# A change to a kernel

A Trainium2 kernel in Tile. Each change is traced through the code before it is run; then its result is given, and at the end why.

## The inputs

From the reference program:

~~~python
D_MODEL = 1024
BATCH = 1
SEQ = 1024
DEPTH = 1
GLA_HEADS = 4
GLA_KEY_DIM = D_MODEL // 2
GLA_VALUE_DIM = D_MODEL
GLA_HEAD_K = GLA_KEY_DIM // GLA_HEADS
GLA_HEAD_V = GLA_VALUE_DIM // GLA_HEADS
GATE_RANK = 16
GATE_NORMALIZER = 16.0
CHUNK = 64
POOL_GROUPS = 4
POOL_WIDTH = D_MODEL // 2
POOL_GROUP_W = POOL_WIDTH // POOL_GROUPS
POOL_OUT_GROUP_W = D_MODEL // POOL_GROUPS
POOL_WINDOWS = (2, 4, 8, 16)
N_BRANCHES = 2
D_FF = -(-8 * D_MODEL // (3 * 256)) * 256
IN_WIDTH = 2 * GLA_KEY_DIM + 2 * GLA_VALUE_DIM + 2 * GATE_RANK + POOL_WIDTH + N_BRANCHES * D_MODEL
EPS = 1e-6
ML_HEADS = 4
ML_QK = 64
ML_V = 128
ML_CONV = 4
ML_CHUNK = 64
MLA_HEADS = 8
MLA_NOPE = 64
MLA_ROPE = 32
MLA_V = 64
MLA_Q_RANK = 256
MLA_KV_RANK = 128
ROPE_THETA = 10000.0
Q_BLOCK = 128
D_FF_2 = 4 * D_MODEL
ML_WIDTH = ML_HEADS * ML_V
MLA_WIDTH = MLA_HEADS * MLA_V
MIX_WIDTH = ML_WIDTH + MLA_WIDTH
QK_COLS = 2 * ML_HEADS * ML_QK
GATE_COLS = 2 * ML_HEADS
_drawn_inputs = setup_inputs
def setup_inputs(seed=0):
    out = dict(first_inputs(seed))
    for name, value in second_inputs(seed + 1).items():
        if name != "x":
            out[name + "_2"] = value
    return out
def setup_inputs(seed=0):
    import zlib
    import numpy as np
    out = dict(_drawn_inputs(seed))
    spreads = {}
    factors = {'b_decay_fwd': 3.6,
     'b_decay_bwd': 3.493,
     'conv_b_2': 23.009,
     'q_norm_2': 6.955,
     'kv_norm_2': 4.3,
     'ml_head_norm_2': 8.0}
    for name, (base, spread) in spreads.items():
        noise = np.random.default_rng([zlib.crc32(name.encode()), seed]).standard_normal(out[name].shape)
        drawn = base * np.exp(spread * noise) if base else spread * noise
        out[name] = jnp.asarray(drawn.astype(out[name].dtype))
    for name, factor in factors.items():
        out[name] = (out[name] * factor).astype(out[name].dtype)
    return out
~~~

## The kernel

This version passes the check below. Parts that the changes do not touch are left out, as marked.

~~~python
from contextlib import ExitStack
import numpy as np
import concourse.bass as bass
import concourse.tile as tile
from concourse import mybir
from concourse._compat import with_exitstack
from concourse.masks import make_identity
F32 = mybir.dt.float32
F32R = mybir.dt.float32r
BF16 = mybir.dt.bfloat16
I32 = mybir.dt.int32
AF = mybir.ActivationFunctionType
ALU = mybir.AluOpType
AX = mybir.AxisListType
PSUM = bass.MemoryType.PSUM
DRAM = bass.MemoryType.DRAM
P = 128
S = 1024
D = 1024
NT = S // P
KD = D // P
HALF = 512
EPS = 1e-6
# ... lines 24 to 30 stand in the diff
FF = 2816
FF2 = 4096
@with_exitstack
def tile_blocks(ctx, tc, A, out):
    nc = tc.nc
    act, dve, pool, pe, dma = nc.scalar, nc.vector, nc.gpsimd, nc.tensor, nc.sync
    def open_pool(es, name, bufs=1, **kw):
        return es.enter_context(tc.tile_pool(name=name, bufs=bufs, reuse_waits="tile", **kw))
    uid = [0]
    def nm(base):
        uid[0] += 1
        return f"{base}{uid[0]}"
    def f(ap):
        return ap.bitcast(F32)
    const = ctx.enter_context(tc.tile_pool(name="const", bufs=1))
    up = ctx.enter_context(tc.tile_pool(name="up", bufs=1))
# ... lines 47 to 50 left out
    def open_w(nraw=0):
        es = ExitStack()
        W.update(b=open_pool(es, nm("wb")), nraw=nraw, es=es, turn=[])
    def w_either(shape, dtype, n):
        if not W["turn"]:
            W["turn"] = [0, 1, 1, 0]
        return (W["b"] if W["turn"].pop(0) else wa).tile(shape, dtype, tag="w", name=nm(n), bufs=3)
# ... lines 58 to 67 left out
    ident = const.tile([P, P], F32, name="ident")
    make_identity(nc, ident)
    mhalf = const.tile([P, 8], F32, name="mhalf")
    pool.memset(mhalf, -0.5)
    def split(hl_hi, hl_lo, src):
        act.copy(out=hl_hi, in_=src)
        dve.tensor_sub(out=hl_lo, in0=src, in1=hl_hi)
# ... lines 75 to 85 left out
    def wview(w, k0, kn, c0, cn):
        return w[k0 * P:(k0 + kn) * P, c0:c0 + cn].rearrange("(k p) n -> p k n", p=P)
# ... lines 88 to 100 left out
    def panel(src, c0):
        return load_w([wview(src, 0, KD, c0, P)], KD)
    def fm_psum(w, X, half):
        ps = psum_big("psf")
        mm3(ps, [((w[:, 0, k], w[:, 1, k]), act_k(X, k, half)) for k in range(KD)])
        return ps
    def tok_weights(src, segs, a=4, place=None):
        return [load_w([wview(src, a * kg, a, c0, cn) for c0, cn in segs], a, place) for kg in range(KD // a)]
    def tok_psum(ps, X, t, ws):
        a = KD // len(ws)
        mm3(ps, [(act_tok(X, k, t), (ws[k // a][:, 0, k % a, :], ws[k // a][:, 1, k % a, :])) for k in range(KD)])
    def rstd_of(ss, n, width, out, tmp):
        dve.tensor_scalar(out=tmp, in0=ss, scalar1=1.0 / n, scalar2=EPS, op0=ALU.mult, op1=ALU.add)
        pool.tensor_tensor(out=out, in0=tmp, in1=mhalf[:, 0:width], op=ALU.pow)
    def norm_rows(tp, x, g, dst, junk):
        st = tp.tile([P, 4], F32, tag="st", name=nm("st"), bufs=4)
        act.activation(out=junk, in_=x, func=AF.Square, accum_out=st[:, 0:1])
        rstd_of(st[:, 0:1], D, 1, st[:, 2:3], st[:, 1:2])
        dve.scalar_tensor_tensor(out=dst, in0=x, scalar=st[:, 2:3], in1=g, op0=ALU.mult, op1=ALU.mult)
    def norm_add(tp, x, g, res, cuts=1, eng=pool):
        st = tp.tile([P, 4], F32, tag="st", name=nm("st"), bufs=4)
        xg = tp.tile([P, D], F32, tag="xn", name=nm("xg"), bufs=2)
        n = D // cuts
        cc = [slice(i * n, (i + 1) * n) for i in range(cuts)]
        for i, c in enumerate(cc):
            junk = tp.tile([P, D], BF16, tag="junk", name=nm("junk"), bufs=1)
            act.activation(out=junk[:, c], in_=x[:, c], func=AF.Square, accum_out=st[:, i:i + 1])
            eng.tensor_mul(out=xg[:, c], in0=x[:, c], in1=g[:, c])
        if cuts > 1:
            dve.tensor_add(out=st[:, 0:1], in0=st[:, 0:1], in1=st[:, 1:2])
        rstd_of(st[:, 0:1], D, 1, st[:, 2:3], st[:, 3:4])
        for c in cc:
            dve.scalar_tensor_tensor(out=res[:, c], in0=xg[:, c], scalar=st[:, 2:3], in1=res[:, c], op0=ALU.mult, op1=ALU.add)
            yield c
    def to_fm(pst, tag, xn, X, t):
        half, o = t // 4, (t % 4) * P
        for g in range(2):
            ps = pst.tile([P, 4, P], F32, tag=tag, name=nm("pt"))
            for j in range(4):
                k = 4 * g + j
                pe.transpose(ps[:, j, :], xn[:, k * P:(k + 1) * P], ident)
            d = X[g][half]
            split(d[:, :, 0, o:o + P], d[:, :, 1, o:o + P], ps)
    def bcast_row(tp_, src, n, tag, bufs=1):
        t = tp_.tile([P, n], F32, tag=tag, name=nm(tag), bufs=bufs)
        dma.dma_start(out=t, in_=src.partition_broadcast(P))
# ... lines 147 to 176 left out
        dma.dma_start(out=xt, in_=x_tok[t * P:(t + 1) * P, :])
# ... lines 178 to 181 left out
    def proj_v_tile(h, ws, t):
        if t == 0:
            v_un[h] = up.tile([P, NT, 2, 256], F32R, tag="u", name=nm("v"), bufs=6)
# ... lines 185 to 194 left out
    wlr_raw = za.tile([P, KD, 32], F32, name="wlr_raw")
    wlr = za.tile([P, 2, KD, 3, 32], F32R, name="wlr")
# ... lines 197 to 200 left out
    def decay_weights():
        for i, n in enumerate(("b_decay_fwd", "b_decay_bwd")):
            dma.dma_start(out=bdec[:, i, :], in_=A[n][0].rearrange("(h p) -> p h", p=P))
        dma.dma_start(out=wlr_raw, in_=wview(w_in, 0, KD, 3072, 32))
        for i in range(3):
            act.copy(out=wlr[:, 0, :, i], in_=wlr_raw)
# ... lines 207 to 213 left out
    for t in range(NT):
        xt = xts.pop(t)
        if t + 3 < NT:
# ... lines 217 to 223 left out
        if t % 4 == 3:
            hf = t // 4
            c = slice(hf * HALF, (hf + 1) * HALF)
            ps = ps0.tile([P, 512], F32, tag="z", name=nm("pl"))
            mm3(ps[0:96], [((wlr[:, 0, k].rearrange("p a b -> p (a b)"), wlr[:, 1, k].rearrange("p a b -> p (a b)")), act_k(hT, k, hf)) for k in range(KD)])
            act.copy(out=lrT[:, c], in_=ps[0:96])
            dve.tensor_sub(out=lrT[32:64, c], in0=ps[32:64], in1=lrT[32:64, c])
    act.copy(out=wst, in_=wraw)
# ... lines 232 to 234 left out
    for h0 in range(0, GH, 2):
# ... lines 236 to 238 left out
        for i, (h, d) in enumerate(items):
            e, a = e4[:, i], a4[:, i]
            for hf in range(2):
                c = slice(hf * HALF, (hf + 1) * HALF)
                ps = ps0.tile([P, 512], F32, tag="z", name=nm("psz"))
                pe.matmul(ps, wst[:, d, h * P:(h + 1) * P], lrT[:, c], start=True, stop=True)
                act.activation(out=e[:, c], in_=ps, func=AF.Abs, bias=bdec[:, d, h:h + 1])
                dve.tensor_scalar(out=a[:, c], in0=ps, scalar1=bdec[:, d, h:h + 1], scalar2=0.0, op0=ALU.add, op1=ALU.min)
        act.activation(out=e4, in_=e4, func=AF.Exp, scale=-1.0)
        act.activation(out=e4, in_=e4, func=AF.Ln, bias=1.0)
        for i, (h, d) in enumerate(items):
            e, a = e4[:, i], a4[:, i]
            pool.tensor_sub(out=a, in0=a, in1=e)
            if d == 0:
                dve.tensor_tensor_scan(out=e, data0=cmask[:, 0:S], data1=a, initial=0.0, op0=ALU.mult, op1=ALU.add)
            else:
                dve.tensor_tensor_scan(out=e[:, ::-1], data0=cmask[:, 1:S + 1][:, ::-1], data1=a[:, ::-1], initial=0.0, op0=ALU.mult, op1=ALU.add)
            dma.dma_start(out=p_scr[d, h], in_=e)
    q_t, k_t = {}, {}
    def proj_qk(h):
        for d_, c0, tag, sc in ((q_t, 0, "q", float(P) ** -0.5), (k_t, 512, "k", 1.0)):
            w = panel(w_in, c0 + h * P)
            t = ga_.tile([P, S], F32, tag=tag, name=nm(tag), bufs=2)
            for hf in range(2):
                ps = fm_psum(w, hT, hf)
                act.activation(out=t[:, hf * HALF:(hf + 1) * HALF], in_=ps, func=AF.Copy, scale=sc)
                d_[h] = t
                yield
    def proj_head(h):
        yield from proj_qk(h)
        if h > 0:
            ws = v_weights(h)
            for t in range(NT):
                proj_v_tile(h, ws, t)
                yield
    def gate_panel(i):
# ... lines 275 to 277 left out
        for hf in range(2):
            ps = fm_psum(w, hT, hf)
            tt = ga_.tile([P, HALF], F32, tag="tg", name=nm("tg"), bufs=2)
            act.activation(out=tt, in_=ps, func=AF.Tanh, scale=0.5)
# ... lines 282 to 293 left out
        for _ in proj_head(h):
# ... lines 295 to 301 left out
        dma.dma_start(out=pv, in_=p_scr[d, h][:, c])
# ... lines 303 to 337 left out
        ps = psm.tile([P, 512], F32, tag="tr", name=nm("pk"))
# ... lines 339 to 356 left out
    def gla_group(i):
# ... lines 358 to 363 left out
        for j in ((0, 1) if d == 0 else (1, 0)):
            t = 2 * g + j
            v = v_un[h][:, t]
            S_prev, st = state.get((h, d), (None, None))
            sc = psm.tile([P, 512], F32, tag="sc", name=nm("sc"))
# ... lines 369 to 380 left out
            if d == 1:
                s_ = gp.tile([P, P], F32, tag="sb", name=nm("sb"), bufs=8)
# ... lines 383 to 385 left out
                if st is not None:
                    po = psm.tile([P, 512], F32, tag="o", name=nm("po"))
                    mm3(po[:, 0:256], [inter(qhl, j, st)])
                    o_ = gp.tile([P, 256], F32, tag="ob", name=nm("ob"), bufs=7)
                    act.copy(out=o_, in_=po[:, 0:256])
                    ob[h, t] = o_
            else:
                s_ = sb.pop((h, t))
                act.copy(out=s_[0:64, 64:128], in_=sc[0:64, 64:128])
                dve.copy_predicated(s_[0:64, 0:64], selu[0:64, 0:64], sc[0:64, 0:64])
                dve.copy_predicated(s_[64:128, 64:128], selu[64:128, 64:128], sc[64:128, 128:192])
                sh = gp.tile([P, 2, P], F32R, tag="sh", name=nm("sh"), bufs=2)
                act.copy(out=sh[:, 0], in_=s_)
                pool.tensor_sub(out=sh[:, 1], in0=s_, in1=sh[:, 0])
                po = psm.tile([P, 512], F32, tag="o", name=nm("po"))
                prs = [((sh[:, 0], sh[:, 1]), (v[:, 0], v[:, 1]))]
                if st is not None:
                    prs.insert(0, inter(qhl, j, st))
                mm3(po[:, 0:256], prs)
                gla_out(h, t, po, ob.pop((h, t), None))
    ostage = {}
    def gla_out(h, t, po, o_b):
        o_ = gp.tile([P, 256], F32, tag="on", name=nm("on"), bufs=2)
        if o_b is None:
            act.copy(out=o_, in_=po[:, 0:256])
        else:
            dve.tensor_add(out=o_, in0=po[:, 0:256], in1=o_b)
        st = gp.tile([P, 4], F32, tag="gst", name=nm("gst"), bufs=4)
        jk = gp.tile([P, 256], BF16, tag="gj", name=nm("gj"), bufs=1)
        act.activation(out=jk, in_=o_, func=AF.Square, accum_out=st[:, 0:1])
        rstd_of(st[:, 0:1], 256, 1, st[:, 2:3], st[:, 1:2])
        act.activation(out=o_, in_=o_, func=AF.Copy, scale=st[:, 2:3])
        ps = psm.tile([P, 512], F32, tag="tr", name=nm("pon"))
        for j in range(2):
            pe.transpose(ps[:, j * P:(j + 1) * P], o_[:, j * P:(j + 1) * P], ident)
# ... lines 421 to 423 left out
        act.copy(out=os_[:, :, (t % 2) * P:(t % 2 + 1) * P], in_=ps[:, 0:256].rearrange("p (j s) -> p j s", j=2))
# ... lines 425 to 427 left out
    for h in range(GH):
        if 0 < h < GH - 1:
            for _ in proj_head(h + 1):
                pass
        for _ in range(PANELS[h]):
            i = next(n_panels)
            for _ in (gate_panel(i) if i < 16 else r_panel(i - 16)):
                pass
        with tc.high_priority(offset=GLA_AHEAD):
# ... lines 437 to 439 left out
    ps2 = open_pool(ctx, "ps2", bufs=2, space=PSUM)
    def psum_y(n):
        return ps2.tile([P, 512], F32, tag="y", name=nm(n), bufs=2)
# ... lines 443 to 446 left out
    dma.dma_start(out=gn, in_=A["gla_norm"][0].rearrange("(k p) -> p k", p=P))
    dve.tensor_scalar(out=gn, in0=gn, scalar1=0.5, scalar2=None, op0=ALU.mult)
    psc = const.tile([P, 8], F32, name="psc")
    dma.dma_start(out=psc, in_=A["pool_scale"][0].rearrange("(k p) -> p k", p=P))
    edge = pp.tile([P, 4, 2, 8], F32, name="edge")
    dma.dma_start(out=edge, in_=A["pool_edge"].rearrange("g s e -> (g s e)").partition_broadcast(P))
    og = [[sbuf_u("og") for h in range(2)], [None, None]]
    wpr = pp.tile([P, 4, 256], F32, tag="pd", name="wpr", bufs=2)
    dma.dma_start(out=wpr, in_=A["w_pool_group"][0].rearrange("g k n -> k g n"))
    wpool = pp.tile([P, 2, 4, 256], F32R, name="wpool")
    split(wpool[:, 0], wpool[:, 1], wpr)
    def pool_group(g):
# ... lines 459 to 464 left out
        for hf in range(2):
            ps = fm_psum(w, hT, hf)
            act.copy(out=u[:, 8 + hf * HALF:8 + (hf + 1) * HALF], in_=ps)
        n = S + win - 1
        src, o = u, 8 - hw
        step = 1
        while step < win:
            n -= step
            dst = pp.tile([P, S + 16], F32, tag="pd", name=nm("pd"), bufs=2)
            dve.tensor_add(out=dst[:, 0:n], in0=src[:, o:o + n], in1=src[:, o + step:o + step + n])
            src, o = dst, 0
            step *= 2
        dve.tensor_mul(out=src[:, 0:8], in0=src[:, 0:8], in1=edge[:, g, 0, :])
        dve.tensor_mul(out=src[:, S - 8:S], in0=src[:, S - 8:S], in1=edge[:, g, 1, :])
        dve.scalar_tensor_tensor(out=src[:, 0:S], in0=src[:, 0:S], scalar=1.0 / win, in1=u[:, 8:8 + S], op0=ALU.mult, op1=ALU.subtract)
        pl = pp.tile([P, 2, S], F32R, tag="pl", name=nm("pl"), bufs=1)
        split(pl[:, 0], pl[:, 1], src[:, 0:S])
        return pl
    def pool_out(g, pl):
        for e in range(2):
# ... lines 485 to 487 left out
            pool.tensor_scalar(out=tb, in0=tb, scalar1=1.0, scalar2=psc[:, j:j + 1], op0=ALU.add, op1=ALU.mult)
            for hf in range(2):
                c = slice(hf * HALF, (hf + 1) * HALF)
                ps = psum_y("psp")
# ... lines 492 to 494 left out
    def gate_r(j):
        if j >= N_SR:
            w = panel(w_in, 2048 + j * P)
        on = tpp.tile([P, S], F32, tag="on", name=nm("on"), bufs=2)
        dma.dma_start(out=on, in_=on_scr[j * P:(j + 1) * P, :])
        for hf in range(2):
            c = slice(hf * HALF, (hf + 1) * HALF)
# ... lines 502 to 504 left out
            else:
                ps = fm_psum(w, hT, hf)
                act.activation(out=tt, in_=ps, func=AF.Tanh, scale=0.5)
                dve.scalar_tensor_tensor(out=tt, in0=tt, scalar=1.0, in1=ps, op0=ALU.add, op1=ALU.mult)
            dve.scalar_tensor_tensor(out=tt, in0=on[:, c], scalar=gn[:, j:j + 1], in1=tt, op0=ALU.mult, op1=ALU.mult)
# ... lines 510 to 522 left out
    for j in range(8):
        w = panel(A["w_branch_gla"][0], j * P)
        ta = tpp.tile([P, S], F32, tag="on", name=nm("ta"), bufs=2)
        dma.dma_start(out=ta, in_=ta_scr[j * P:(j + 1) * P, :])
        yb = ogp.tile([P, S], F32, tag="yb", name=nm("yb"), bufs=2)
        dma.dma_start(out=yb, in_=yb_scr[j * P:(j + 1) * P, :])
        for hf in range(2):
            c = slice(hf * HALF, (hf + 1) * HALF)
            ps = fm_psum(w, og, hf)
            dve.scalar_tensor_tensor(out=ta[:, c], in0=ta[:, c], scalar=1.0, in1=ps, op0=ALU.add, op1=ALU.mult)
            pool.tensor_add(out=ta[:, c], in0=ta[:, c], in1=yb[:, c])
            o_ = mg[j // 4][hf]
            act.activation(out=o_[:, j % 4, 0], in_=ta[:, c], func=AF.Copy, scale=0.5)
            dve.scalar_tensor_tensor(out=o_[:, j % 4, 1], in0=ta[:, c], scalar=0.5, in1=f(o_[:, j % 4, 0]), op0=ALU.mult, op1=ALU.subtract)
# ... lines 537 to 545 left out
    for t in range(NT):
        xt = xps[t // 4].tile([P, D], F32, tag="x1", name=nm("x1"), bufs=4)
        dma.dma_start(out=xt, in_=x_tok[t * P:(t + 1) * P, :])
        x1.append(xt)
    g_ffn = bcast_row(tpp, A["norm_ffn"], D, "gb")
    h2 = {}
    def out_proj(src, X, fn, last, ws=None):
# ... lines 553 to 556 left out
        for qd in range(2):
            ws = ws or tok_weights(src, [(qd * 256, 256)])
            for t in range(NT):
                quarter(qd, ws, t)
            ws = None
        wl = [tok_weights(src, [(qd * 256, 256)]) for qd in (2, 3)]
        stages = len(last)
        for t in range(NT + stages - 1):
            if t < NT:
                quarter(2, wl[0], t)
                quarter(3, wl[1], t)
            for k in range(stages):
                if 0 <= t - k < NT:
                    last[k](t - k)
    def add_x1(qd, t, ps):
        c = slice(qd * 256, (qd + 1) * 256)
        dve.tensor_add(out=x1[t][:, c], in0=x1[t][:, c], in1=ps)
    def to_blocks(xn, B, t):
        if t == 0:
            B.update(B11=sbuf_u("b11"), B21=sbuf_u("b21"))
        if t == 4:
            B.update(B22=sbuf_u("b22"), T=up.tile([P, KD, HALF], F32, tag="u", name=nm("T"), bufs=6))
        o = (t % 4) * P
        c = slice(o, o + P)
        for g in range(2):
            ps = ps2.tile([P, 4, P], F32, tag="tr", name=nm("pt"))
            for j in range(4):
                k = 4 * g + j
                pe.transpose(ps[:, j, :], xn[:, k * P:(k + 1) * P], ident)
# ... lines 586 to 596 left out
        dma.dma_start(out=x1_scr[t * P:(t + 1) * P, :], in_=x1[t])
# ... lines 598 to 600 left out
    dma.dma_start(out=ropec, in_=A["rope_c"])
    posi = tpp.tile([P, S], I32, tag="cy", name="posi", bufs=2)
    dma.dma_start(out=posi, in_=A["positions_2"].partition_broadcast(P))
# ... lines 604 to 606 left out
    dve.tensor_scalar(out=ang, in0=ang, scalar1=ropec[:, 0:1], scalar2=None, op0=ALU.mult)
# ... lines 608 to 615 left out
    for big in (4096.0, 1.0):
        ph = 0.0 if big > 1 else ropec[:, 1:2]
        dve.tensor_scalar(out=nn, in0=ang, scalar1=1.0 / (two_pi * big), scalar2=ph, op0=ALU.mult, op1=ALU.add)
        dve.tensor_scalar(out=nn, in0=nn, scalar1=MAGIC, scalar2=None, op0=ALU.add)
        dve.tensor_scalar(out=nn, in0=nn, scalar1=MAGIC, scalar2=None, op0=ALU.subtract)
        for c_ in (cw1, cw2, cw3):
            dve.scalar_tensor_tensor(out=ang, in0=nn, scalar=-c_ * big, in1=ang, op0=ALU.mult, op1=ALU.add)
# ... lines 623 to 625 left out
    dve.tensor_scalar(out=ang, in0=ang, scalar1=ropec[:, 3:4], scalar2=None, op0=ALU.mult)
    dve.memset(ang[0:64], 1.0)
    dma.dma_start(out=rope_scr, in_=ang)
    out_proj(A["w_out"][0], mg, add_x1, (norm_x1, lambda t: to_blocks(xns.pop(t), h2, t)), ws_out)
    tp.close()
    PRE = 4
    UNITS = (("P1", "P2"), ("P5", "P6"), ("P3", "P7"), ("P4",))
    def wide_in(src, cols, B, consume, side):
        es = ExitStack()
        fa = open_pool(es, nm("fa"), side=side)
        fi = open_pool(es, nm("fi"))
        fi4 = open_pool(es, nm("fi4"), side="right")
        raws, ts, X = {}, {}, {}
        def tmp(tag, bufs):
            return (fa if tag == "t" else fi).tile([P, HALF], F32, tag=tag, name=nm(tag), bufs=bufs)
# ... lines 641 to 647 stand in the diff
            for T, k in ((T1, 0), (T2, 4)):
                for j in range(4):
                    c = slice(j * P, (j + 1) * P)
                    split(T[:, :, 0, c], T[:, :, 1, c], Tf[:, k:k + 4, c])
            T3 = fi4.tile([P, 4, 2, HALF], F32R, name=nm("T3"))
            t4s = []
            for j in range(4):
                c = slice(j * P, (j + 1) * P)
                t3 = fi.tile([P, 4, P], F32, tag="c", name=nm("tf"), bufs=4)
                t4 = fi.tile([P, 4, P], F32, tag="g", name=nm("tf"), bufs=8)
                pool.tensor_sub(out=t3, in0=Tf[:, 4:8, c], in1=b11[:, :, 0, c])
                dve.tensor_sub(out=t3, in0=t3, in1=b11[:, :, 1, c])
                split(T3[:, :, 0, c], T3[:, :, 1, c], t3)
                pool.tensor_sub(out=t4, in0=b21[:, :, 0, c], in1=Tf[:, 4:8, c])
                dve.tensor_add(out=t4, in0=t4, in1=b21[:, :, 1, c])
                t4s.append(t4)
            T4 = sbuf_u("T4")
            for j in range(4):
                c = slice(j * P, (j + 1) * P)
                split(T4[:, :, 0, c], T4[:, :, 1, c], t4s[j])
            X.update(P1=b11, P2=b21, P3=b22, P4=T4, P5=T1, P6=T2, P7=T3)
        sums = {}
        def operands(i, u):
            raw = raws[i]
            a11, a12, a21, a22 = (raw[:, 4 * k:4 * k + 4, m * P:(m + 1) * P] for m, k in ((0, 0), (0, 1), (1, 0), (1, 1)))
            n = 4 * len(UNITS[u])
            if u in (1, 2):
                v = fi.tile([P, KD, P], F32, tag="s", name=nm("s"), bufs=2)
# ... lines 676 to 679 left out
                else:
                    pool.tensor_sub(out=v[:, 0:4], in0=a12, in1=sums.pop(i)[:, 4:8])
# ... lines 682 to 684 left out
            W["turn"] = [(i + u + (u > 0 and i < PRE)) % 2]
# ... lines 686 to 688 left out
        def product(i, p, w, e):
# ... lines 690 to 693 left out
            if p == "P1" or p == "P5":
                t = ts[p, i] = tmp("t", 7)
                act.copy(out=t, in_=ps)
# ... lines 697 to 722 left out
        seq = [(i, 0) for i in range(PRE)] + [(i, u) for i in range(len(cols)) for u in range(4) if u or i >= PRE]
        ops = {}
        LEAD = 2
        for n in range(len(seq) + LEAD):
            if n == PRE:
                combos()
            if n < len(seq):
                i, u = seq[n]
                if i not in raws:
                    load(i)
                if u == 2 and i + 1 < len(cols) and i + 1 not in raws:
                    load(i + 1)
                ops[i, u] = operands(i, u)
            if n >= LEAD:
                i, u = seq[n - LEAD]
                w = ops.pop((i, u))
# ... lines 739 to 771 left out
    def ffn_in(i, m, hf, c, tmp):
        if i % 2 == 0:
            g_ = tmp("g", 8)
            act.activation(out=g_, in_=c, func=AF.Tanh, scale=0.5)
            dve.scalar_tensor_tensor(out=g_, in0=g_, scalar=1.0, in1=c, op0=ALU.add, op1=ALU.mult)
            gts_[m, hf] = g_
        else:
            g_ = gts_.pop((m, hf))
            dve.scalar_tensor_tensor(out=g_, in0=g_, scalar=0.5, in1=c, op0=ALU.mult, op1=ALU.mult)
            spill_hidden(f_scr, fl_scr, FF // 256, i // 2, m, hf, g_, blocks_.setdefault(i // 2, {}), tmp)
    wide_in(A["w_ffn_in"][0], [c0 + 256 * i for i in range(FF // 256) for c0 in (0, FF)], h2, ffn_in, "left")
    def wide_out(src, scr, last_scr, n_tiles, groups, turns, init, tail):
        eo, el = ExitStack(), ExitStack()
        accb = open_pool(eo, nm("accb"), side="right")
        XB = accb.tile([P, 4, D], F32, name=nm("XB"))
        acc = open_pool(eo, nm("acc"), side="right")
        XA = acc.tile([P, 4, D], F32, name=nm("XA"))
        accl = open_pool(el, nm("accl"), side="right")
        a7 = accl.tile([P, 4, HALF], F32, name=nm("a7"))
        lo_, hi_ = slice(0, HALF), slice(HALF, D)
# ... lines 792 to 795 left out
        def rows(j, n, e):
            t = raw_tile([P, n, D], F32, "or")
            dma.dma_start(out=t, in_=src[2 * j * P:2 * (j + n) * P, :].rearrange("(k e p) n -> e p k n", e=2, p=P)[e])
            return t
        G = {}
        def operand(gi, p, si):
# ... lines 802 to 809 left out
            if gi == 0 and p in ("P1", "P5"):
                if si == 0:
                    W["turn"] = list(turns[0][p])
                    G["a", p] = factor(j, sum(groups[0]), lambda s_: raw_tile(s_, F32, "ar"))
                o_ = j - subs[gi][0][0]
                a = G["a", p][:, o_:o_ + q]
            else:
                a = factor(j, q, lambda s_: accl.tile(s_, F32, tag="ar", name=nm("ar"), bufs=4))
# ... lines 818 to 843 left out
        def product(gi, p, si, w):
            q = subs[gi][si][1]
            end = si == len(subs[gi]) - 1
            if si == 0:
                open_ps["now"] = [psum_big("pw") if banks[0] % 2 == 0 else psum_y("pw") if t % 2 else
                                  ps2.tile([P, 512], F32, tag="tr", name=nm("pw"), bufs=2) for t in range(4)]
                banks[0] += 1
            for t in range(4):
                c = slice(t * P, (t + 1) * P)
# ... lines 853 to 861 left out
                with tc.high_priority(offset=OUT_AHEAD):
                    if gi == 0 and not (init is not None and p in ("P2", "P3", "P4")):
                        act.copy(out=d, in_=ps)
# ... lines 865 to 868 left out
        def final(j):
# ... lines 870 to 877 left out
            else:
# ... lines 879 to 881 left out
                dma.dma_start(out=r, in_=src[(kf + 2 * j) * P:(kf + 2 * j + 2) * P, :].rearrange("(k p) n -> p k n", p=P))
# ... lines 883 to 889 left out
        for n in range(len(prep)):
            if n == 2 and init is not None:
# ... lines 892 to 894 left out
            if prep[n][0] is None:
# ... lines 896 to 902 left out
            if 0 <= n - LEAD < len(seq):
                product(*seq[n - LEAD], ops.pop(seq[n - LEAD]))
        x22 = []
        if init is not None:
# ... lines 907 to 909 left out
        for n in range(len(prep) - LEAD, len(seq)):
            product(*seq[n], ops.pop(seq[n]))
        for t in range(4):
            a2, a3, a4, a5 = XA[:, t, lo_], XA[:, t, hi_], XB[:, t, lo_], XB[:, t, hi_]
            pool.tensor_add(out=a2, in0=a2, in1=a1[:, t])
# ... lines 915 to 920 left out
            if init is not None:
# ... lines 922 to 924 left out
        for t in range(NT):
            x = (XA, XB)[t // 4][:, t % 4]
            o = slice((t % 4) * P, (t % 4 + 1) * P)
            for e in range(2):
                c = slice(e * HALF, (e + 1) * HALF)
                ps = psum_y("py")
# ... lines 931 to 937 left out
    def ffn_tail():
        es1 = ExitStack()
        fp = open_pool(es1, "fp", side="right")
        g_fin = bcast_row(fp, A["norm_final"].unsqueeze(0), D, "gb", 2)
        g_pre = bcast_row(fp, A["norm_pre_mix_2"], D, "gb", 2)
        def ffn_last(t, x1):
# ... lines 944 to 950 left out
            to_fm(ps2, "tr", x1, aT, t)
# ... lines 952 to 961 left out
    dma.dma_start(out=bg, in_=A["b_gates_2"].partition_broadcast(P))
    gts = vpl.tile([P, NT, 8], F32, name="gts")
    qn_b = bcast_row(c2, A["q_norm_2"], 256, "qnb")
    kvn_b = bcast_row(c2, A["kv_norm_2"], 128, "kvnb")
    def small_norm(src, n, g, dst):
        jk = c2.tile([P, 256], BF16, tag="sj", name=nm("sj"), bufs=1)
        st = c2.tile([P, 4], F32, tag="st", name=nm("st"), bufs=4)
        act.activation(out=jk[:, 0:n], in_=src, func=AF.Square, accum_out=st[:, 0:1])
        rstd_of(st[:, 0:1], n, 1, st[:, 2:3], st[:, 1:2])
        dve.scalar_tensor_tensor(out=dst, in0=src, scalar=st[:, 2:3], in1=g, op0=ALU.mult, op1=ALU.mult)
    def fn_gates(t, ps):
# ... lines 973 to 976 left out
        act.copy(out=cn[:, 128:192], in_=ps[:, 136:200])
        dma.dma_start(out=cn_scr[t * P:(t + 1) * P, 256:448], in_=cn)
    va = []
    for t in range(NT):
        v_ = vpl.tile([P, 4, 130], F32, tag="va", name=nm("va"), bufs=8)
        pool.memset(v_[:, :, 128:130], 1.0)
        va.append(v_)
    def fn_v(e, t, ps):
        act.copy(out=va[t][:, 2 * e:2 * e + 2, 0:128], in_=ps[:, 0:256].rearrange("p (h d) -> p h d", h=2))
    ws = tok_weights(w_in2, [(512, 256), (1536, 8), (1800, 128), (1928, 32), (1944, 16), (1928, 16)], 2)
    for t in range(NT):
# ... lines 988 to 991 left out
    logf = vpl.tile([P, NT, 4], F32, name="logf")
    lg2 = vpl.tile([P, NT, 4], F32, name="lg2")
    act.activation(out=logf, in_=gts[:, :, 4:8], func=AF.Abs)
    act.activation(out=logf, in_=logf, func=AF.Exp, scale=-1.0)
# ... lines 996 to 1003 left out
    cols = vpl.tile([P, NT, 20], F32, name="cols")
    mprev = m0
    for t in range(NT):
        pt = ps2.tile([P, 512], F32, tag="tr", name=nm("pg"))
        pe.transpose(pt[0:4, 0:P], gts[:, t, 0:4], ident)
        pe.transpose(pt[0:4, P:2 * P], logf[:, t, :], ident)
# ... lines 1010 to 1012 left out
        dve.tensor_tensor_scan(out=b_, data0=ro[:, 0, :], data1=pt[0:4, P:2 * P], initial=0.0, op0=ALU.mult, op1=ALU.add)
# ... lines 1014 to 1016 left out
        dve.tensor_scalar(out=rw[:, 2, :], in0=M_, scalar1=-1.0, scalar2=mprev, op0=ALU.mult, op1=ALU.add)
        dve.tensor_scalar(out=rw[:, 3, :], in0=rw[:, 0, :], scalar1=M_[:, P - 1:P], scalar2=None, op0=ALU.subtract)
        mprev = rw[:, 1, P - 1:P]
        pc = ps2.tile([P, 512], F32, tag="tr", name=nm("pc"))
        for i in range(5):
            pe.transpose(pc[:, 4 * i:4 * i + 4], rw[:, i, :], ident[0:4, 0:4])
        dve.tensor_copy(out=cols[:, t, :], in_=pc[:, 0:20])
    act.activation(out=cols[:, :, 4:8], in_=cols[:, :, 4:8], func=AF.Exp, scale=-1.0)
    act.activation(out=cols[:, :, 12:16], in_=cols[:, :, 12:16], func=AF.Exp)
# ... lines 1026 to 1028 left out
        dma.dma_start(out=cw_t[:, :, i], in_=A["conv_w_2"][0, i].rearrange("(j p) -> p j", p=P))
    dma.dma_start(out=cb_t, in_=A["conv_b_2"][0].rearrange("(j p) -> p j", p=P))
    mqk = up.tile([P, 2, 2, S], F32, tag="u", name="mqk", bufs=6)
    for j in range(4):
# ... lines 1033 to 1038 left out
        for hf in range(2):
            ps = fm_psum(w, aT, hf)
            act.copy(out=xpd[:, 3 + hf * HALF:3 + (hf + 1) * HALF], in_=ps)
        y_ = cp.tile([P, S], F32, tag="cy", name=nm("cy"), bufs=1)
        dve.tensor_scalar(out=y_, in0=xpd[:, 3:3 + S], scalar1=cw_t[:, j, 3:4], scalar2=cb_t[:, j:j + 1], op0=ALU.mult, op1=ALU.add)
        for i in range(3):
            dve.scalar_tensor_tensor(out=y_, in0=xpd[:, i:i + S], scalar=cw_t[:, j, i:i + 1], in1=y_, op0=ALU.mult, op1=ALU.add)
        z_ = xpd[:, 0:S]
        act.activation(out=z_, in_=y_, func=AF.Tanh, scale=0.5)
        dve.scalar_tensor_tensor(out=z_, in0=z_, scalar=1.0, in1=y_, op0=ALU.add, op1=ALU.mult)
        act.activation(out=mqk[:, j // 2, j % 2], in_=z_, func=AF.Copy, scale=0.5 if j < 2 else 0.0625)
    for t in range(NT):
# ... lines 1051 to 1054 left out
    mla = open_pool(ml, "mla", side="right")
    W["es"].close()
    open_w(2)
    at = ExitStack()
    ap0 = open_pool(at, "ap0")
    mlp_ = open_pool(ml, "mlp", side="right")
    hnb = bcast_row(mla, A["ml_head_norm_2"], 512, "hnb")
    dve.tensor_scalar(out=hnb, in0=hnb, scalar1=0.5, scalar2=None, op0=ALU.mult)
# ... lines 1063 to 1066 left out
    def fill_cq():
        ws = fill_weights(1544)
        for t in range(NT):
# ... lines 1070 to 1075 left out
    def fill_gate(e):
        ws = fill_weights(1024 + 256 * e)
        for t in range(NT):
# ... lines 1079 to 1081 left out
            act.activation(out=to, in_=ps[:, 0:256], func=AF.Tanh, scale=0.5)
# ... lines 1083 to 1085 left out
    dma.dma_start(out=rt, in_=rope_scr)
    dup = ap0.tile([P, P], F32, name="dup")
    dma.dma_start(out=dup, in_=A["dup_c"])
    at_t = {}
    def att_latents():
# ... lines 1091 to 1096 left out
        dma.dma_start(out=wkr, in_=A["w_ukv_2"][0].rearrange("p (h x d) -> p h x d", h=8, x=2))
        for x_ in range(2):
            act.copy(out=wkv[:, 0, x_], in_=wkr[:, :, x_, :])
            dve.tensor_sub(out=wkv[:, 1, x_], in0=wkr[:, :, x_, :], in1=wkv[:, 0, x_])
        for t in range(NT):
            c = slice(t * P, (t + 1) * P)
# ... lines 1103 to 1108 left out
            for i, o in enumerate((0, 128, 256, 320)):
                pe.transpose(pt[:, i, :], cn[:, o:o + P], ident)
            act.copy(out=ckT[:, 0, c], in_=pt[:, 2, :])
            dve.tensor_sub(out=ckT[:, 1, c], in0=pt[:, 2, :], in1=ckT[:, 0, c])
            dve.tensor_mul(out=krp[64:128, t % 2 * P:(t % 2 + 1) * P], in0=pt[64:128, 3, :], in1=rt[64:128, c])
            act.copy(out=cqT[:, :, 0, c], in_=pt[:, 0:2, :])
            dve.tensor_sub(out=cqT[:, :, 1, c], in0=pt[:, 0:2, :], in1=cqT[:, :, 0, c])
            if t % 2 == 1:
                c = slice((t - 1) * P, (t + 1) * P)
                ps = psum_big("pkr")[:, 0:256]
                pe.matmul(ps, dup[64:128], krp[64:128], start=True, stop=True)
                act.copy(out=kT3[64:128, 0, c], in_=ps[64:128])
                dve.tensor_sub(out=kT3[64:128, 1, c], in0=ps[64:128], in1=kT3[64:128, 0, c])
            yield
    def att_values():
        ckT, kT3, wkv = (at_t[n] for n in ("ckT", "kT3", "wkv"))
        kT2 = up.tile([P, 2, 2, S], F32R, tag="u", name="kT2", bufs=6)
        Vt = [up.tile([P, 4, 2, HALF], F32R, tag="u", name=nm("Vt"), bufs=6) for _ in range(2)]
        at_t.update(kT2=kT2, Vt=Vt)
        for i in range(2):
            for hf in range(2):
                c = slice(hf * HALF, (hf + 1) * HALF)
                pool.tensor_copy(out=kT2[64:128, i, :, c], in_=kT3[64:128, :, c])
        for t in range(NT):
            c = slice(t * P, (t + 1) * P)
            ps = psum_big("pv")
            mm3(ps, [((ckT[:, 0, c], ckT[:, 1, c]), (wkv[:, 0, 1].rearrange("p h d -> p (h d)"), wkv[:, 1, 1].rearrange("p h d -> p (h d)")))])
            vt = Vt[t // 4].rearrange("p t l n -> p t (l n)")[:, t % 4, :].rearrange("p (a e l d) -> p a e l d", a=4, e=2, l=2)
            ps4 = ps.rearrange("p (a e d) -> p a e d", a=4, e=2)
            for e in range(2):
                act.copy(out=vt[:, :, e, e, :], in_=ps4[:, :, e, :])
                dve.tensor_sub(out=vt[:, :, e, 1 - e, :], in0=ps4[:, :, e, :], in1=vt[:, :, e, e, :])
            yield
    def all_units():
        yield from fill_cq()
        lat = att_latents()
        for _ in fill_gate(0):
            yield
            next(lat)
        yield from fill_gate(1)
# ... lines 1149 to 1203 stand in the diff
                pe.matmul(kv[:, 0:260], kw[:, h0:h0 + 2].rearrange("p a b -> p (a b)"), va[t][:, h0:h0 + 2].rearrange("p a b -> p (a b)"), start=True, stop=True)
                for h2_ in range(2):
                    r = slice(64 * h2_, 64 * h2_ + 64)
                    if C_ is None:
# ... lines 1208 to 1221 stand in the diff
        dve.tensor_mul(out=st[:, 8:12], in0=st[:, 8:12], in1=st[:, 4:8])
        rstd_of(st[:, 8:12], 128, 4, st[:, 12:16], st[:, 4:8])
# ... lines 1224 to 1238 stand in the diff
    fw.close()
    ap_ = open_pool(at, "ap", side="right")
    apb = open_pool(at, "apb", side="right")
    maskb = ap_.tile([P, P], BF16, name="maskb")
    idb = ap_.tile([P, P], BF16, name="idb")
    pool.memset(maskb, 0.0)
    pool.affine_select(out=maskb, in_=maskb, pattern=[[-1, P]], compare_op=ALU.is_ge, fill=-1e30, base=0, channel_multiplier=1)
    dve.tensor_copy(out=idb, in_=ident)
    cqT, ckT, kT2, wkv, Vt = (at_t[n] for n in ("cqT", "ckT", "kT2", "wkv", "Vt"))
    def V(t, h):
        return Vt[t // 4].rearrange("p t l n -> p t (l n)")[:, t % 4, h * P:(h + 1) * P]
    for h in range(2):
        mixT[1][h] = sbuf_u("mixT")
    asc = 96.0 ** -0.5
    wq3 = A["w_uq_2"][0].rearrange("(k p) n -> p k n", p=P)
    def att_q(h):
# ... lines 1255 to 1258 left out
        act.activation(out=wq[:, 0], in_=wr, func=AF.Copy, scale=asc)
        dve.scalar_tensor_tensor(out=wq[:, 1], in0=wr, scalar=asc, in1=f(wq[:, 0]), op0=ALU.mult, op1=ALU.subtract)
        qT = ap_.tile([P, 2, S], F32R, tag="qT", name=nm("qT"), bufs=2)
        for hf in range(2):
            c = slice(hf * HALF, (hf + 1) * HALF)
            ps = psum_y("pq")
# ... lines 1265 to 1267 left out
            act.copy(out=qT[:, 0, c], in_=qf)
            pool.tensor_sub(out=qT[:, 1, c], in0=qf, in1=qT[:, 0, c])
        return qT
    def att_rows(qT, kT, t, sums, pr):
        n = (t + 1) * P
        c = slice(t * P, (t + 1) * P)
        st = ap_.tile([P, 2], F32, tag="ast", name=nm("ast"), bufs=4)
        pcs = []
        for i, k0 in enumerate(range(0, n, HALF)):
# ... lines 1277 to 1284 left out
            dve.tensor_reduce(out=st[:, i:i + 1], in_=ps[:, 0:kn], axis=AX.X, op=ALU.max, negate=True)
            pcs.append((ps, k0, kn))
        if len(pcs) > 1:
            dve.tensor_tensor(out=st[:, 0:1], in0=st[:, 0:1], in1=st[:, 1:2], op=ALU.min)
        for i, (ps, k0, kn) in enumerate(pcs):
            act.activation(out=pr[:, k0:k0 + kn], in_=ps[:, 0:kn], func=AF.Exp, bias=st[:, 0:1], accum_out=sums[:, t, i:i + 1])
    kTs = [at_t["kT3"], kT2[:, 0], kT2[:, 1]]
    def att_keys(hp):
        for hf in range(2):
            c = slice(hf * HALF, (hf + 1) * HALF)
            ps = psum_y("pkn")
            mm3(ps, [((wkv[:, 0, 0, 2 * hp:2 * hp + 2].rearrange("p h d -> p (h d)"), wkv[:, 1, 0, 2 * hp:2 * hp + 2].rearrange("p h d -> p (h d)")), (ckT[:, 0, c], ckT[:, 1, c]))])
            for i in range(2):
                pi = ps[64 * i:64 * i + 64]
                kT = kTs[(2 * hp + i) % 3]
                act.copy(out=kT[0:64, 0, c], in_=pi)
                dve.tensor_sub(out=kT[0:64, 1, c], in0=pi, in1=kT[0:64, 0, c])
    qTs, sums_, hvs, prs_, PTs = {}, {}, {}, {}, {}
    def att_head(h):
        if h == 0:
            qTs[h] = att_q(h)
        if h % 2 == 0:
            att_keys(h // 2)
            sums_[h // 2] = apb.tile([P, 2, NT, 2], F32, tag="sums", name=nm("sums"), bufs=2)
# ... lines 1309 to 1315 left out
    def att_b(h, t):
        b = t // 2
        if t % 2 == 0:
            PTs[h, b] = [apb.tile([P, 4, 2, 256], F32R, tag="PT", name=nm("PT"), bufs=3) for _ in range(1 + b // 2)]
        PT, pr = PTs[h, b], prs_.pop((h, t))
        o = (t % 2) * P
        for g in range((t + 4) // 4):
            m = min(4, t + 1 - 4 * g)
            pt = ps2.tile([P, 4, P], F32, tag="tr", name=nm("ppt"))
            for j in range(m):
                pe.transpose(pt[:, j, :], pr[:, (4 * g + j) * P:(4 * g + j + 1) * P], ident)
            act.copy(out=PT[g][:, 0:m, 0, o:o + P], in_=pt[:, 0:m])
            dve.tensor_sub(out=PT[g][:, 0:m, 1, o:o + P], in0=pt[:, 0:m], in1=PT[g][:, 0:m, 0, o:o + P])
    def att_c(h, b):
        PT = PTs.pop((h, b))
# ... lines 1331 to 1334 left out
        po = psum_y("ppv")
# ... lines 1336 to 1340 left out
        r, r2 = slice(64 * e, 64 * e + 64), slice(64 - 64 * e, 128 - 64 * e)
        c = slice(b * 256, (b + 1) * 256)
        act.copy(out=hv[r, c], in_=po[r2, 0:256])
        dve.tensor_add(out=hv[r, c], in0=po[r, 0:256], in1=hv[r, c])
    Rs = {}
    def att_recip(hp, t0, tn):
# ... lines 1347 to 1350 left out
        pt = ps2.tile([P, 4, P], F32, tag="tr", name=nm("prs"))
        pe.transpose(pt[0:2 * tn, 0, :], rs.rearrange("p e t -> p (e t)"), ident)
        rr = apb.tile([2 * tn, P], F32, tag="rr", name=nm("rr"), bufs=2)
        act.copy(out=rr, in_=pt[0:2 * tn, 0, :])
        c = slice(t0 * P, (t0 + tn) * P)
# ... lines 1356 to 1359 left out
        for e in range(2):
            dma.dma_start(out=Rs[hp][64 * e:64 * e + 64, c], in_=r_scr[hp, e:e + 1, c].broadcast_to([64, tn * P]))
    def att_norm(hp, hf):
        hv, R = hvs[hp], Rs[hp]
        c = slice(hf * HALF, (hf + 1) * HALF)
        pool.tensor_mul(out=hv[:, c], in0=hv[:, c], in1=R[:, c])
        d_ = mixT[1][hf]
        act.copy(out=d_[:, hp, 0], in_=hv[:, c])
# ... lines 1368 to 1373 left out
    def mix_h(t):
# ... lines 1375 to 1379 left out
        pt = psum_y("pmt").rearrange("p (a b) -> p a b", a=4)
        for h in range(4):
            pe.transpose(pt[:, h, :], hm[:, 0, h * P:(h + 1) * P], ident)
# ... lines 1383 to 1386 left out
    rows = [(h, t) for h in range(8) for t in range(NT)]
# ... lines 1388 to 1424 left out
    y = [yps[t // 4].tile([P, D], F32, tag="y", name=nm("y"), bufs=4) for t in range(NT)]
# ... lines 1426 to 1428 left out
    def put_mix(qd, t, ps):
        act.copy(out=y[t][:, qd * 256:(qd + 1) * 256], in_=ps)
    x3s = {}
    def norm_mix(t):
        x2 = tpp.tile([P, D], F32, tag="xr", name=nm("xr"), bufs=3)
        dma.dma_start(out=x2, in_=x2_scr[t * P:(t + 1) * P, :])
        for _ in norm_add(tpp, y[t], g_pm, x2):
            pass
        dma.dma_start(out=x3_scr[t * P:(t + 1) * P, :], in_=x2)
        x3s[t] = x2
    def norm_mlp(t):
        norm_rows(tpp, x3s.pop(t), g_pl, y[t], y[t])
# ... lines 1441 to 1449 left out
    def mlp_tail():
# ... lines 1451 to 1453 left out
        def mlp_last(t, y):
            x3 = fp.tile([P, D], F32, tag="x3", name=nm("x3"), bufs=2)
            dma.dma_start(out=x3, in_=x3_scr[t * P:(t + 1) * P, :])
            end = t == NT - 1
# ... lines 1458 to 1507 left out
~~~

## The check

Each version is built for the chip and then run in the instruction-level simulator with its race detector on. The run must end, and the outputs must be finite and agree with the reference within bounds. A version can fail by a data race, a semaphore race, a deadlock, NaN or inf, wrong values, a read of memory that it has not written, or a refusal by the build. The simulator fills memory that was never written with NaN and refuses most reads of bytes that still belong to an earlier tile. Tile gives a tile its slot at its first write; tiles of one tag take their slots in the order in which the code first writes them, while other ready work may be reordered; a deadlock over slots is found when the kernel is built. The race detector takes semaphore waits and drains, with what follows from them, as order. Queue order serves between TensorE's matmuls and transposes, except in the row-tile case below; on another engine it does not order a compute instruction's write after an earlier compute instruction's read, whatever the distance. It also counts as data races, when nothing orders them, two engines on one PSUM bank and 32-partition quadrant, reads included; two matmuls from different row tiles of one tiling mode into one bank and quadrant; and two Pool instructions in which different Q7 cores both read or both write the same 16 partitions, the cores being counted from each operand's start partition. A wait on an engine's compute instruction covers its earlier compute instructions. Most reads of SBUF or PSUM bytes last written under another tensor's name are refused, padding included.

## Change 1, to the kernel above

~~~diff
--- before.py
+++ after.py
@@ -24,7 +24,6 @@
 GH = 4
 PANELS = (4, 3, 3, 8)
 GLA_AHEAD = 800
-ML_AHEAD = 400
 OUT_AHEAD = 300
 FW = 3
 N_SR = sum(PANELS) - 16
@@ -641,7 +640,7 @@
         def load(i):
             W["turn"] = [i % 2]
             raws[i] = raw_tile([P, KD, 256], F32, "raw")
-            dma.dma_start(out=raws[i], in_=wview(src, 0, KD, cols[i], 256))
+            (dma if i < PRE else act).dma_start(out=raws[i], in_=wview(src, 0, KD, cols[i], 256))
         def combos():
             b11, b21, b22, Tf = B["B11"], B["B21"], B["B22"], B["T"]
             T1, T2 = sbuf_u("T1"), sbuf_u("T2")
@@ -1149,55 +1148,44 @@
         next(lat, None)
         yield from att_values()
     units = all_units()
-    per_chunk = [8, 8, 6, 3, 2, 2, 2, 2]
     mixT = [[None, None], [None, None]]
-    C_ = None
     mq, mk = mqk[:, 0], mqk[:, 1]
-    def ml_chunk(t, C_):
+    mbs, wbs, kws, Cs = {}, {}, {}, {-1: None}
+    def ml_rows(t):
         c = slice(t * P, (t + 1) * P)
-        mb = mla.tile([P, 4, P], F32, tag="mb", name=nm("mb"), bufs=2)
+        mb = mbs[t] = mla.tile([P, 4, P], F32, tag="mb", name=nm("mb"), bufs=3)
         pm = psum_big("pmr")
         for h in range(4):
-            pe.matmul(pm[:, h * P:(h + 1) * P], cols[:, t, 16 + h:17 + h].broadcast_to([P, P]), ident, start=True, stop=True)
-        wb = mla.tile([P, 2, P], F32, tag="wb", name=nm("wb"), bufs=2)
+            pe.transpose(pm[:, h * P:(h + 1) * P], cols[:, t, 16 + h:17 + h].broadcast_to([P, P]), ident)
         pw_ = psum_big("pwr")
-        for j in range(2):
-            for e in range(2):
-                h = 2 * j + e
-                pe.matmul(pw_[64 * e:64 * e + 64, j * P:(j + 1) * P], cols[:, t, 8 + h:9 + h].broadcast_to([P, 64]), ident, start=True, stop=True)
-        act.activation(out=wb, in_=pw_[:, 0:256].rearrange("p (a s) -> p a s", a=2), func=AF.Exp)
+        for h in range(4):
+            pe.matmul(pw_[64 * (h % 2):64 * (h % 2) + 64, h // 2 * P:(h // 2 + 1) * P], cols[:, t, 8 + h:9 + h].broadcast_to([P, 64]), ident, start=True, stop=True)
+        if t < NT - 1:
+            for p2 in range(2):
+                pe.transpose(pw_[:, (2 + p2) * P:(3 + p2) * P], mk[:, p2, c], ident)
         for h in range(4):
             dve.tensor_scalar(out=mb[:, h, :], in0=pm[:, h * P:(h + 1) * P], scalar1=cols[:, t, h:h + 1], scalar2=0.0, op0=ALU.subtract, op1=ALU.max)
         act.activation(out=mb, in_=mb, func=AF.Exp, scale=-1.0)
         pool.tensor_mul(out=mb, in0=mb, in1=selm.unsqueeze(1).broadcast_to([P, 4, P]))
-        mb4 = mb.rearrange("p (a b) s -> p a b s", b=2)
-        for b2 in range(2):
-            sc = psum_y("msc")
-            r = slice(64 * b2, 64 * b2 + 64)
-            for j in range(2):
-                pe.matmul(sc[:, j * P:(j + 1) * P], mk[r, j, c], mq[r, j, c], start=True, stop=True)
-            dve.tensor_mul(out=mb4[:, :, b2, :], in0=sc[:, 0:256].rearrange("p (h s) -> p h s", h=2), in1=mb4[:, :, b2, :])
+        wb = wbs[t] = mla.tile([P, 2, P], F32, tag="wb", name=nm("wb"), bufs=2)
+        act.activation(out=wb, in_=pw_[:, 0:256].rearrange("p (a s) -> p a s", a=2), func=AF.Exp)
+        if t < NT - 1:
+            kw = kws[t] = mla.tile([P, 4, 64], F32, tag="kw", name=nm("mkw"), bufs=2)
+            dve.tensor_tensor(out=kw, in0=pw_[:, 256:512].rearrange("p (h d) -> p h d", h=4), in1=cols[:, t, 12:16].unsqueeze(2).broadcast_to([P, 4, 64]), op=ALU.mult)
+    def ml_scores(t):
+        c = slice(t * P, (t + 1) * P)
+        mb, wb, C_ = mbs[t], wbs.pop(t), Cs[t - 1]
+        sc = psum_y("msc")
+        for h in range(4):
+            r = slice(64 * (h % 2), 64 * (h % 2) + 64)
+            pe.matmul(sc[:, h * P:(h + 1) * P], mk[r, h // 2, c], mq[r, h // 2, c], start=True, stop=True)
+        dve.tensor_mul(out=mb, in0=sc.rearrange("p (h s) -> p h s", h=4), in1=mb)
         if C_ is not None:
-            qw = mlp_.tile([P, 2, P], F32, tag="qw", name=nm("mqw"), bufs=2)
+            qw = qws[t] = mlp_.tile([P, 2, P], F32, tag="qw", name=nm("mqw"), bufs=2)
             pool.tensor_mul(out=qw, in0=mq[:, :, c], in1=wb)
-        nums = []
-        for h2_ in range(2):
-            nu = ps2.tile([P, 512], F32, tag="tr", name=nm("mnu"), bufs=2)
-            for p2 in range(2):
-                r = slice(64 * h2_, 64 * h2_ + 64)
-                o = nu[:, p2 * 130:p2 * 130 + 130]
-                pe.matmul(o, mb4[:, p2, h2_, :], va[t][:, 2 * p2 + h2_], start=True, stop=C_ is None)
-                if C_ is not None:
-                    pe.matmul(o, qw[r, p2], C_[r, p2], start=False, stop=True)
-            nums.append(nu)
         if t < NT - 1:
-            kp = psum_y("mkp")
-            for p2 in range(2):
-                pe.transpose(kp[:, p2 * P:(p2 + 1) * P], mk[:, p2, c], ident)
-            kw = mla.tile([P, 4, 64], F32, tag="kw", name=nm("mkw"), bufs=2)
-            for h in range(4):
-                act.activation(out=kw[:, h], in_=kp[:, h * 64:(h + 1) * 64], func=AF.Copy, scale=cols[:, t, 12 + h:13 + h])
-            Cn = mla.tile([P, 2, 130], F32, tag="C", name=nm("mC"), bufs=2)
+            kw = kws.pop(t)
+            Cn = Cs[t] = mla.tile([P, 2, 130], F32, tag="C", name=nm("mC"), bufs=3)
             for p2 in range(2):
                 kv = psum_y("mkv")
                 h0 = 2 * p2
@@ -1208,14 +1196,25 @@
                         act.copy(out=Cn[r, p2], in_=kv[r, h2_ * 130:h2_ * 130 + 130])
                     else:
                         dve.scalar_tensor_tensor(out=Cn[r, p2], in0=C_[r, p2], scalar=wb[r, p2, P - 1:P], in1=kv[r, h2_ * 130:h2_ * 130 + 130], op0=ALU.mult, op1=ALU.add)
-            C_ = Cn
+    qws = {}
+    def ml_out(t):
+        mb, C_, qw = mbs.pop(t), Cs.pop(t - 1), qws.pop(t, None)
+        nums = mlp_.tile([P, 4, 130], F32, tag="nu", name=nm("nu"), bufs=2)
+        for p2 in range(2):
+            nu = ps2.tile([P, 512], F32, tag="tr", name=nm("mnu"), bufs=2)
+            for h2_ in range(2):
+                r = slice(64 * h2_, 64 * h2_ + 64)
+                h = 2 * p2 + h2_
+                o = nu[:, h2_ * 130:h2_ * 130 + 130]
+                pe.matmul(o, mb[:, h, :], va[t][:, h], start=True, stop=C_ is None)
+                if C_ is not None:
+                    pe.matmul(o, qw[r, p2], C_[r, p2], start=False, stop=True)
+            act.copy(out=nums[:, 2 * p2:2 * p2 + 2], in_=nu[:, 0:260].rearrange("p (h e) -> p h e", h=2))
         st = mlp_.tile([P, 16], F32, tag="mst", name=nm("mst"), bufs=2)
         jk = mlp_.tile([P, P], BF16, tag="mj", name=nm("mj"), bufs=1)
-        for b2 in range(2):
-            n3 = nums[b2][:, 0:260].rearrange("p (h e) -> p h e", h=2)
-            act.activation(out=st[:, b2:b2 + 3:2], in_=n3[:, :, 128], func=AF.Abs)
-            for a2 in range(2):
-                act.activation(out=jk, in_=n3[:, a2, 0:128], func=AF.Square, accum_out=st[:, 4 + 2 * a2 + b2:5 + 2 * a2 + b2])
+        act.activation(out=st[:, 0:4], in_=nums[:, :, 128], func=AF.Abs)
+        for h in range(4):
+            act.activation(out=jk, in_=nums[:, h, 0:128], func=AF.Square, accum_out=st[:, 4 + h:5 + h])
         dve.tensor_max(st[:, 0:4], st[:, 0:4], cols[:, t, 4:8])
         dve.reciprocal(out=st[:, 0:4], in_=st[:, 0:4])
         dve.tensor_mul(out=st[:, 8:12], in0=st[:, 0:4], in1=st[:, 0:4])
@@ -1224,15 +1223,14 @@
         dve.tensor_mul(out=st[:, 8:12], in0=st[:, 12:16], in1=st[:, 0:4])
         hn = mlp_.tile([P, 512], F32, tag="hn", name=nm("hn"), bufs=1)
         for h in range(4):
-            dve.scalar_tensor_tensor(out=hn[:, h * P:(h + 1) * P], in0=nums[h % 2][:, (h // 2) * 130:(h // 2) * 130 + 128],
+            dve.scalar_tensor_tensor(out=hn[:, h * P:(h + 1) * P], in0=nums[:, h, 0:128],
                                      scalar=st[:, 8 + h:9 + h], in1=hnb[:, h * P:(h + 1) * P], op0=ALU.mult, op1=ALU.mult)
         dma.dma_start(out=h_scr[t * P:(t + 1) * P, :], in_=hn)
-        return C_
-    for t in range(NT):
-        for _ in range(per_chunk[t]):
+    for s_ in range(NT + 2):
+        for part, t in ((ml_out, s_ - 2), (ml_scores, s_ - 1), (ml_rows, s_)):
+            if 0 <= t < NT:
+                part(t)
             next(units, None)
-        with tc.high_priority(offset=ML_AHEAD):
-            C_ = ml_chunk(t, C_)
     for _ in units:
         pass
     ml.close()
~~~

### Trace

1. The hunks, in order.
- Hunk 1 removes `ML_AHEAD`.
- Hunk 2, `load(i)` in `wide_in`: for `i >= PRE` the weight DMA into `raws[i]` ([P, 8, 256] F32) is issued from `act` instead of `dma`.
- Hunk 3 splits `ml_chunk` into `ml_rows` and `ml_scores`. `pm` is filled by transposes. `pw_` takes the `mk` transposes in columns 256:512 (formerly `kp`). `kw` comes from one DVE op. The four score matmuls go into one `sc` tile (formerly two). `mb` and `C` go from bufs 2 to 3.
- Hunk 4 adds `ml_out`: `nu` is per `p2` instead of per `h2_`, and is copied to a new SBUF tile `nums` [P, 4, 130], tag "nu", bufs 2.
- Hunk 5: `hn` reads `nums` from SBUF, and the driver becomes a three-stage loop over `s_` in 0..9 without `high_priority`.

2. Hunk 1. The only printed use of `ML_AHEAD` is the `high_priority` line that hunk 5 deletes, so no printed line refers to the missing name.

3. Hunk 2. Is `act` a legal issuer? Source and destination are both F32 with no cast, and the Trainium skill, "DMA: Bandwidth & Descriptors", states that ACT issues plain DMAs through HWDGE as SP does. With `PRE = 4`, i = 0..3 stay on `dma`. For the first FFN i = 4..21 move to `act`. Can the wait for a free raw slot block ACT work that would free it? `load(i + 1)` sits at `u == 2` of column i, and the raw of column i - 1 is read only by `operands(i - 1, u)`, traced earlier. `raw_tile` and its bufs are left out, so the count cannot be completed.

4. `pm` in `ml_rows`. `pe.transpose(pm[:, h*P:(h+1)*P], cols[:, t, 16+h:17+h].broadcast_to([P, P]), ident)` gives out[i, j] = in[j, i] = cols[j, t, 16+h]. The old matmul gave lhsT.T @ ident, with out[i, j] = lhsT[j, i], the same number. All 128 partitions are contracted, so there is no row tiling. Columns 16:20 are written by `dve.tensor_copy(out=cols[:, t, :], in_=pc[:, 0:20])`.

5. `pw_`. h = 0 writes partitions 0:64, columns 0:128; h = 1 writes 64:128, 0:128; h = 2 writes 0:64, 128:256; h = 3 writes 64:128, 128:256. These are column tiles with K = 128, and each pair at the same columns lands on disjoint quadrants. The transposes fill 256:384 and 384:512 for t < 7, so 512 fp32 make exactly one bank. Does a later `start=True` spoil earlier data? It clears bits only, and nothing here accumulates. ACT reads 0:256 and DVE reads 256:512 of the same bank; Tile serializes two different engines on one bank of one tile. At t = 7 columns 256:512 are neither written nor read, both being under `t < NT - 1`.

6. `kw`. The transpose of `mk[:, p2, c]` puts head 2*p2 + e at columns 256 + 128*p2 + 64*e, which is 256 + 64*h. The rearrange with h = 4 matches, and `cols[:, t, 12:16]` scales per head as the old ACT copies did. Only one input is in PSUM.

7. Scores in `ml_scores`. Before: `sc = psum_y("msc")` stood inside `for b2 in range(2)`, so rows 0:64 and rows 64:128 of `mk`/`mq` each had their own tile. After, one `sc` serves all four:
- h = 0: operands `mk[0:64, 0, c]`, `mq[0:64, 0, c]`, output `sc[:, 0:128]`;
- h = 1: operands `mk[64:128, 0, c]`, `mq[64:128, 0, c]`, output `sc[:, 128:256]`;
- h = 2: rows 0:64, output 256:384; h = 3: rows 64:128, output 384:512.
`psum_y` returns [P, 512] F32, 2 KiB per partition, one bank. Each output spans 128 partitions, all four quadrants. K is 64 for all four, so they share one tiling mode, and the row tile alternates 0, 64, 0, 64.

8. Does anything order h = 0 before h = 1? The Trainium skill, "PSUM — Partial Sum Buffer", states that different row tiles cannot write one bank at once, that software must synchronise them, and that different columns of the same bank and quadrant still collide. Tile gives two TensorE instructions on one tile queue order only, and queue order does not count between different row tiles of one tiling mode that write one bank and quadrant. The two matmuls are neighbours in the loop with no line between them. Their outputs are disjoint. Their inputs in `mqk` were complete long before. The only reader, `dve.tensor_mul(out=mb, in0=sc..., in1=mb)`, follows all four. No wait on h = 0 stands in front of h = 1. The pair is unordered on one bank and quadrant, first at `s_ = 1`, `ml_scores(0)`, and again for t = 1..7. The values themselves are indexed correctly: `mb[:, h]` was `mb4[:, a, b]` with h = 2a + b.

9. `nu` in `ml_out`. Before, one `nu` tile held only one `r`. Now for t >= 1 a tile receives, in order: K = 128 into 0:130, `qw[0:64, p2]` into 0:130, K = 128 into 130:260, `qw[64:128, p2]` into 130:260. The two K = 64 matmuls come from different row tiles into one bank; the full-array matmul between them is ordered by queue only, with no wait. This is a second candidate of the same class, first at `s_ = 3`, `ml_out(1)`. The accumulation is sound: the second `start=True` comes after the first group has stopped. The copy reads 0:260, all written.

10. Slots. `mb[t]` is written at s = t and last read at s = t + 2, where `ml_out` runs before `ml_rows`: at most three live, bufs 3. `wb` and `kw` are read at s = t + 1 before the next write: bufs 2 suffice. `Cs[t]` is written at s = t + 1, read by `ml_scores(t+1)` at t + 2, popped by `ml_out(t+1)` at t + 3. At s = 3, `ml_out(1)` pops C0, then `ml_scores(2)` reads C1 and writes C2: within 3. `ml_out(0)` pops key -1, which holds None; `ml_out(7)` pops C6, written by `ml_scores(6)`. `qws` is defined before the loop calls `ml_scores`.

11. Statistics. `st[:, 0:4]` takes head h in column h, as `st[:, b2:b2+3:2]` did, and `4 + h` equals `4 + 2*a2 + b2`. The units advance 30 times in the loop, and `for _ in units` drains the rest.

12. Space. Growth per partition: `mb` 2048 B, `C` about 1040 B, `nums` 2 × 2080 B, about 7.2 KiB. The pool totals are left out, so the sum cannot be formed.

13. Weighing. A refusal for space or a slot deadlock at build would come first, but no printed line shows either. The row-tile conflict in `sc` of step 8 holds on every schedule and is met at `ml_scores(0)`, ahead of the `nu` conflict of step 9. The forecast is a data race on the `msc` PSUM bank.

Verdict before the run: it fails with a data race (chance of passing: 4 in 100).

### Result

The version failed with a data race.

~~~text
PsumBankConflict: PSUM bank conflict (core 0): PE WRITE(msc2390_14431) and the earlier PE WRITE(msc2390_14431) both use PSUM bank 4, partitions 0-31, and nothing orders them: the earlier instruction is PE instruction #8239 and engine PE is only synchronized with PE instructions through #8184. PSUM collision: two Tensor Engine matmuls from different row tiles (stationary operands at SBUF partitions 0 and 64, tiling mode 64x128) write the same PSUM bank quadrant (partitions 0-127 and 0-127) without ordering. The PE array runs different row tiles of one tiling mode concurrently; on trn2 this is NRT error 1004 (PSUM_COLLISION) at 4 or more fp32 columns per matmul and silently wrong sums at 1-2 columns.
Prior Instruction I-14432 :  PE Matmult out=[dt.float32@msc2390_14431_set:[[512, 128], [1, 128]]] in=[dt.float32@mqk_13755_set:[[4096, 64], [1, 128]], dt.float32@mqk_13755_set+2048:[[4096, 64], [1, 128]]] start_tensor_calc=True stop_tensor_calc=True tile_size=(64, 128) tile_position=(0, 0) 
Current Instruction I-14433 :  PE Matmult out=[dt.float32@msc2390_14431_set+128:[[512, 128], [1, 128]]] in=[dt.float32@mqk_13755_set+262144:[[4096, 64], [1, 128]], dt.float32@mqk_13755_set+264192:[[4096, 64], [1, 128]]] start_tensor_calc=True stop_tensor_calc=True tile_size=(64, 128) tile_position=(64, 0) 
~~~

## Trying a fix

Step 8 found it: `msc2390` in bank 4 is the single `sc`. I-14432 (offset 0, position (0, 0)) is h = 0; I-14433 (offset 128, position (64, 0)) is h = 1, with PE synchronised only through #8184. Step 9's `nu` mixes both row tiles too and is split likewise.

~~~diff
--- before.py
+++ after.py
@@ -1176,9 +1176,11 @@
         c = slice(t * P, (t + 1) * P)
         mb, wb, C_ = mbs[t], wbs.pop(t), Cs[t - 1]
-        sc = psum_y("msc")
-        for h in range(4):
-            r = slice(64 * (h % 2), 64 * (h % 2) + 64)
-            pe.matmul(sc[:, h * P:(h + 1) * P], mk[r, h // 2, c], mq[r, h // 2, c], start=True, stop=True)
-        dve.tensor_mul(out=mb, in0=sc.rearrange("p (h s) -> p h s", h=4), in1=mb)
+        mb4 = mb.rearrange("p (a b) s -> p a b s", b=2)
+        for b2 in range(2):
+            sc = psum_y("msc")
+            r = slice(64 * b2, 64 * b2 + 64)
+            for j in range(2):
+                pe.matmul(sc[:, j * P:(j + 1) * P], mk[r, j, c], mq[r, j, c], start=True, stop=True)
+            dve.tensor_mul(out=mb4[:, :, b2, :], in0=sc[:, 0:256].rearrange("p (h s) -> p h s", h=2), in1=mb4[:, :, b2, :])
         if C_ is not None:
             qw = qws[t] = mlp_.tile([P, 2, P], F32, tag="qw", name=nm("mqw"), bufs=2)
@@ -1201,14 +1203,15 @@
         mb, C_, qw = mbs.pop(t), Cs.pop(t - 1), qws.pop(t, None)
         nums = mlp_.tile([P, 4, 130], F32, tag="nu", name=nm("nu"), bufs=2)
-        for p2 in range(2):
+        nums4 = nums.rearrange("p (a b) e -> p a b e", b=2)
+        for h2_ in range(2):
             nu = ps2.tile([P, 512], F32, tag="tr", name=nm("mnu"), bufs=2)
-            for h2_ in range(2):
-                r = slice(64 * h2_, 64 * h2_ + 64)
+            r = slice(64 * h2_, 64 * h2_ + 64)
+            for p2 in range(2):
                 h = 2 * p2 + h2_
-                o = nu[:, h2_ * 130:h2_ * 130 + 130]
+                o = nu[:, p2 * 130:p2 * 130 + 130]
                 pe.matmul(o, mb[:, h, :], va[t][:, h], start=True, stop=C_ is None)
                 if C_ is not None:
                     pe.matmul(o, qw[r, p2], C_[r, p2], start=False, stop=True)
-            act.copy(out=nums[:, 2 * p2:2 * p2 + 2], in_=nu[:, 0:260].rearrange("p (h e) -> p h e", h=2))
+            act.copy(out=nums4[:, :, h2_, :], in_=nu[:, 0:260].rearrange("p (h e) -> p h e", h=2))
         st = mlp_.tile([P, 16], F32, tag="mst", name=nm("mst"), bufs=2)
         jk = mlp_.tile([P, P], BF16, tag="mj", name=nm("mj"), bufs=1)
~~~

Each `sc` and each `nu` now receives K = 64 matmuls from one row tile only, and a slot is reused only after its DVE or ACT reader. Head 2a + b still lands in `mb[:, h]` and `nums[:, h]`. No SBUF is added; one more "y" allocation per chunk rotates through the same two banks. The main risk is a different fault later in the run, which the stop at `ml_scores(0)` would have hidden. Chance of passing: 88 in 100.

The patched version passed the check.

The run confirms that keeping the K = 64 matmuls of each PSUM tile to one row tile removes the reported conflict, and that the check finds no fault in the patched version. It does not show whether the old `nu` pattern was a second fault. The patched version was not run on a chip. The patch cures the fault and keeps the three stages. It gives up the merged `sc` and its single DVE multiply, and the grouping of `nu` by `p2`. The `nu` hunks were not tested alone, so their need is not proven.

## Why change 1 failed

The rule stands in the message and in the Trainium skill, "PSUM — Partial Sum Buffer", which agree: different row tiles of one tiling mode may not write one bank and quadrant at once, and software must synchronise them, since queue order does not serve there. Before the change, `sc = psum_y("msc")` inside `for b2 in range(2)` protected these lines, with one live tile per `r` and so separate banks.

A chip would be harmed: at 128 fp32 columns per matmul the skill page gives error 1004.

The trace in hindsight. Steps 7 and 8 decided it and hold: they name the pair of matmuls that the message reports. One figure in step 12 is off: 2048 + 1040 + 4160 = 7248 B is about 7.1 KiB, not 7.2, which changes nothing in the outcome.

Steps 3 and 12 rested on left-out lines (`raw_tile`, the pool totals). The first run reached the simulator, so the build accepted the space and the slots, and the patched version passed with the ACT-issued DMA kept. The `nu` candidate of step 9 stays unsettled: the first run stopped earlier, and the patched version removed that pattern, so it was not run by itself.

To carry over. When a change merges PSUM tiles or swaps loop order around matmuls that use row tiles, list each matmul's tiling mode, operand start partition, output bank and quadrants, and the waits between them; two matmuls of one tiling mode from different row tiles into one bank and quadrant can collide, even at disjoint columns, unless more than queue order stands between them.
